# A change to a kernel

A Trainium2 kernel in raw Bass. Each change is traced through the code before it is run; then its result is given, and at the end why.

## The inputs

From the reference program:

~~~python
D_MODEL = 1024
BATCH = 1
SEQ = 256
DEPTH = 1
HEAD_DIM = 64
MOBA_HEADS = 8
MOBA_WIDTH = MOBA_HEADS * HEAD_DIM
MOBA_BLOCK = 256
MOBA_TOPK = 3
MOBA_Q_CHUNK = 16
DIFF_HEADS = 4
DIFF_QK_DIM = HEAD_DIM
DIFF_V_DIM = 2 * HEAD_DIM
DIFF_WIDTH = DIFF_HEADS * DIFF_V_DIM
MIX_WIDTH = MOBA_WIDTH + DIFF_WIDTH
IN_SPLITS = (MOBA_WIDTH, MOBA_WIDTH, MOBA_WIDTH,
             DIFF_HEADS * 2 * DIFF_QK_DIM, DIFF_HEADS * 2 * DIFF_QK_DIM, DIFF_WIDTH)
IN_COLS = sum(IN_SPLITS)
ATTN_Q_BLOCK = 128
ROPE_THETA = 10000.0
EPS = 1e-6
NEG_INF = -1e30
PEER_HEADS = 8
PEER_NKEYS = 128
PEER_EXPERTS = PEER_NKEYS * PEER_NKEYS
PEER_DK = 256
PEER_HALF = PEER_DK // 2
PEER_TOPK = 16
PEER_TOK_CHUNK = 128
MEM_LEN = 256
N_BRANCH = 3
MIX_W = D_MODEL // 2
CONV_K = 3
SB_HEADS = 8
SB_HEAD_DIM = MIX_W // SB_HEADS
SB_BLOCK = 128
RET_HEADS = 4
RET_HEAD_DIM = MIX_W // RET_HEADS
RET_CHUNK = 128
XA_HEADS = 4
XA_HEAD_DIM = D_MODEL // XA_HEADS
D_FF = 4 * D_MODEL
ROPE_BASE = 10000.0
def setup_inputs(seed=0):
    out = dict(first_inputs(seed))
    for name, value in second_inputs(seed + 1).items():
        if name != "x":
            out[name + "_2"] = value
    return out
def setup_inputs(seed=0):
    import zlib
    import numpy as np
    out = dict(_drawn_inputs(seed))
    spreads = {}
    factors = {'attn_norm': 3.49,
     'q_norm_moba': 6.968,
     'k_norm_moba': 8.0,
     'q_norm_diff': 8.0,
     'k_norm_diff': 8.0,
     'lambda_k1': 183.936,
     'lambda_q2': 7.039,
     'lambda_k2': 8.0,
     'moba_out_gain': 7.491,
     'diff_out_gain': 8.0,
     'ffn_norm': 8.0,
     'norm_mix_g_2': 3.257,
     'b_gate_2': 8.0,
     'conv_b_2': 7.764,
     'ret_norm_g_2': 8.0,
     'norm_xa_g_2': 8.0,
     'norm_mem_g_2': 8.0,
     'norm_mlp_g_2': 16.607,
     'final_g_2': 21.632,
     'lambda_q1': 64.0}
    for name, (base, spread) in spreads.items():
        noise = np.random.default_rng([zlib.crc32(name.encode()), seed]).standard_normal(out[name].shape)
        drawn = base * np.exp(spread * noise) if base else spread * noise
        out[name] = __import__('jax').numpy.asarray(drawn.astype(out[name].dtype))
    for name, factor in factors.items():
        out[name] = (out[name] * factor).astype(out[name].dtype)
    return out
~~~

## The kernel

This version passes the check below. Parts that the changes do not touch are left out, as marked.

~~~python
from contextlib import ExitStack
import numpy as np
import concourse.bass as bass
from concourse import mybir
F32 = mybir.dt.float32
F32R = mybir.dt.float32r
U32 = mybir.dt.uint32
ALU = mybir.AluOpType
ACT = mybir.ActivationFunctionType
AX = mybir.AxisListType.X
P = 128
D = 1024
KT = D // P
T = 256
TT = T // P
EPS = 1e-6
NEG = -1e30
LAMBDA_INIT = 0.2
RING = 4
CHUNK = 1024
SC = 384
PEER_H, PEER_K, NKEY = 8, 16, 128
EXPERTS = NKEY * NKEY
UNITS = TT * PEER_H
SLOTS = UNITS * PEER_K
# ... lines 26 to 33 stand in the diff
FIRST = {}
N_CHUNKS = 0
for _name, _n in STREAM:
    FIRST[_name] = N_CHUNKS
    N_CHUNKS += _n
C1 = {}
_c = 0
for _name, _n in [("ident", 128), ("iota", 128), ("g_attn", 8), ("g_ffn", 8), ("g_mix", 8), ("g_mem", 8),
# ... lines 42 to 56 left out
    _c += _n
N_C3 = _c
LAST = {_name: FIRST[_name] + _n - 1 for _name, _n in STREAM}
BEFORE = {"ffn": "w_out", "mix": "query", "xa": "w_o", "mlp": "xo", "final": "mlp_down"}
HALVES = {"mix": [(0, 0), (1, 0), (0, 1), (1, 1)]}
# ... lines 62 to 67 stand in the diff
        order.append((key, chunk))
    def norm(name):
        for g in range(4):
            add((name, "hT", g))
    def natural(name, n_cols, kc, first):
        for n in range(n_cols):
            for t in range(TT):
                early = name in BEFORE.values() and n == n_cols - 1 and t == 0
                add((name, n, t), None if early else first + (n + 1) * kc - 1)
    def transposed(name, n, first):
        for c in range(n):
            add((name, c), first + 2 * c + 1)
    norm("attn")
    natural("w_in", 6, 4, FIRST["w_in"])
    norm("mem")
    for g in range(4):
        for half in range(2):
            add(("qkT", g, half))
    for step in range(12 + 4):
        for keys, _, _ in memory_work(step):
            for key, chunk in keys:
                add(key, chunk)
# ... lines 90 to 95 left out
            add(("pv", step - 4))
    for keys, _, _ in memory_work(16):
        for key, chunk in keys:
            add(key, chunk)
    for g in range(4):
# ... lines 101 to 114 stand in the diff
    for w in range(2):
        for hp in range(2):
            add(("rT", w, hp))
    for h in range(8):
        add(("z", h))
    transposed("in_conv", 6, FIRST["in_conv"])
    for h in range(4):
        add(("rs", h))
    for c in range(6):
        add(("in_gate", c), FIRST["in_gate"] + 2 * c + 1)
# ... lines 125 to 128 left out
    for c in range(6, 12):
        add(("in_gate", c), FIRST["in_gate"] + 2 * c + 1)
# ... lines 131 to 136 left out
    for n in range(3):
        for c in range(2):
            for half in range(2):
                add(("branch", n, c, half), FIRST["branch"] + 4 * n + 2 * c + half)
    natural("w_o", 2, 4, FIRST["w_o"])
    norm("xa")
    transposed("xq", 4, FIRST["xq"])
    for h in range(4):
        add(("xs", h))
# ... lines 146 to 149 left out
            add(("xo_h", h - 1))
    natural("xo", 2, 4, FIRST["xo"])
    norm("mlp")
    transposed("mlp_up", 16, FIRST["mlp_up"])
    natural("mlp_down", 2, 16, FIRST["mlp_down"])
    table, results, last = {}, 0, -1
    for n, (key, chunk) in enumerate(order):
        last = chunk if chunk is not None else last
        results += chunk is None
        table[key] = (n, chunk, results, last)
    return table
DVE_CHUNKS = [FIRST["w_in"] + 4 * g + 7 for g in range(4)]
def sums_before(name, t):
    count = sum(len(HALVES.get(m, "tt")) for m in NORMS[:NORMS.index(name)])
    if name not in HALVES:
        return count + t + 1
    return count + 1 + max(i for i, (_, tile) in enumerate(HALVES[name]) if tile == t)
# ... lines 167 to 169 left out
def memory_work(step):
    return [([((name, n), FIRST[name] + 2 * n + 1)] if name == "xk" else
             [((name, n, t), FIRST[name] + 4 * n + 3) for t in range(TT)], name, n)
            for (name, n), at_step in MEMORY_STEPS.items() if at_step == step]
def split_order():
    keys = []
    for name in ("attn", "mem", "mixT", "ffn", "mix", "reT", "sbT", "xa", "xo_h", "mlp"):
# ... lines 177 to 180 left out
    return {key: i + 1 for i, key in enumerate(keys)}
def build(nc, x_in, mem_in, stream, sub_keys, experts, ffn_rows, c1_in, c2_in, c3_in, fg_in, out):
    at = plan()
    with ExitStack() as ctx:
        sems = {}
        def S(name):
            if name not in sems:
                sems[name] = ctx.enter_context(nc.semaphore(name))
            return sems[name]
# ... lines 190 to 198 left out
        ring = tensor("ring", [RING, CHUNK])
        w_hi = tensor("w_hi", [RING, CHUNK], F32R)
        w_lo = tensor("w_lo", [RING, CHUNK], F32R)
# ... lines 202 to 204 left out
        xs = tensor("x_res", [TT, D])
        c1 = tensor("c1", [N_C1])
        stat = tensor("stat", [512])
        diag_mem = tensor("diag", [DIAGS * P])
# ... lines 209 to 216 left out
        slot_loaded = [S(f"slot_loaded{s}") for s in range(RING)]
        bank_evacuated = [S(f"bank_evacuated{b}") for b in range(8)]
        chunk_done, result_done = S("chunk_done"), S("result_done")
        def A(off, n):
            return arena[:, off:off + n]
        def con(name):
            o, n = C1[name]
            return c1[:, o:o + n]
# ... lines 225 to 231 left out
        ident = con("ident")
# ... lines 233 to 237 left out
        xn = tiles(A(0, 2048))
# ... lines 239 to 251 left out
        hd_ss = [stats(16) for _ in range(4)]
        hd_rs = [stats(16) for _ in range(4)]
        nmax, psums, prec = stats(32), stats(32), stats(32)
        lam = stats(8)
        o_ss, o_rs = stats(24), stats(24)
# ... lines 257 to 263 stand in the diff
        top_u = A(14368, 32).bitcast(U32).rearrange("p (w n) -> p w n", w=2)
        top_f = A(14400, 32).rearrange("p (w n) -> p w n", w=2)
        pos_u = A(14432, 16).bitcast(U32)
        half_u = A(14464, 32).bitcast(U32).rearrange("p (w n) -> p w n", w=2)
        half_f = A(14496, 32).rearrange("p (w n) -> p w n", w=2)
# ... lines 269 to 271 left out
        cand = A(14592, 256)
        same = A(14848, 512)
        best_s = A(15360, 256).rearrange("p (u n) -> p u n", u=UNITS)
        expert_u = A(15616, 256).bitcast(U32)
        gates = A(15872, 256)
# ... lines 277 to 283 stand in the diff
        ebuf = A(3072, 8 * SC).rearrange("p (h n) -> p h n", h=8)
        sv, rq, rk, rv, rg = (tiles(A(6144 + 1024 * i, 1024)) for i in (2, 0, 1, 3, 4))
        nat2 = [rq, rk, sv, rv, rg]
        rqr, rkr, rt2 = A(11776, 1024), A(12800, 1024), A(13824, 1024)
# ... lines 288 to 296 left out
        o_c3 = {k: A(a + o - first, n) for k, (o, n) in C3.items()
                for a, first, w in c3_parts if first <= o < first + w}
# ... lines 299 to 310 left out
        def open_bank(pe, key):
            n = at[key][0]
            if n >= 8:
                pe.wait_ge(bank_evacuated[n % 8], n // 8)
            return banks[n % 8]
        def take(eng, key):
            n, chunk, results, _ = at[key]
            if chunk is None:
                eng.wait_ge(result_done, results)
            else:
                eng.wait_ge(chunk_done, chunk + 1)
            return banks[n % 8]
        def evac_sem(key):
            return bank_evacuated[at[key][0] % 8]
        def wait_evacuated(eng, key):
            n = at[key][0]
            eng.wait_ge(bank_evacuated[n % 8], n // 8 + 1)
        def used_by(eng, slot):
            n_tile = PEER_H * PEER_K
            if slot % n_tile == n_tile - 1:
                eng.wait_ge(result_done, at[("y", slot // n_tile, 1)][2])
            else:
                eng.wait_ge(S("slot_used"), slot - slot // n_tile + 1)
        class Own:
            def __init__(self, eng, name):
                self.eng, self.sem, self.n = eng, S(name), 0
            def mark(self, ins):
                ins.then_inc(self.sem, 1)
                self.n += 1
            def sync(self):
                if self.n:
                    self.eng.wait_ge(self.sem, self.n)
# ... lines 343 to 346 left out
        def nat_keys(name):
            if name == "y":
                return [(("y", t, half), t, slice(512 * half, 512 * half + 512))
                        for t in range(TT) for half in range(2)]
            return [((name, n, t), t, slice(512 * n, 512 * n + 512)) for n in range(2) for t in range(TT)]
        ADDED = {"ffn": "w_out", "mix": "y", "xa": "w_o", "mlp": "xo", "final": "mlp_down"}
        seq = {m: i for i, m in enumerate(NORMS)}
# ... lines 354 to 356 left out
        def _(sp):
            for t in range(TT):
                sp.dma_start(xs[:, t, :], x_in[:, t, :]).then_inc(S(f"x_loaded{t}"), 16)
            for c in range(RING):
# ... lines 361 to 363 left out
            with sp.Fori(1, N_CHUNKS // RING) as it:
                for s in range(RING):
                    sp.wait_ge(S("lo_made"), it * RING + (s - RING + 1))
                    sp.dma_start(ring[:, s, :], stream[it * RING + s]).then_inc(slot_loaded[s], 16)
# ... lines 368 to 372 left out
        def _(pe):
            def weight(c, cols):
                return w_hi[:, c % RING, cols], w_lo[:, c % RING, cols]
# ... lines 376 to 381 left out
            def natural(name, kc, n, lhs, first, ready=None):
                out_t = [open_bank(pe, (name, n, t)) for t in range(TT)]
                def pair(i, t):
                    for kk in range(2):
                        k = 2 * i + kk
                        mm = product(out_t[t][:, :], [part[:, t * P:(t + 1) * P] for part in lhs(k)],
                                     weight(first + n * kc + i, slice(kk * 512, (kk + 1) * 512)),
                                     k == 0, k == 2 * kc - 1)
                    return mm
                tail = RING if at[(name, n, 0)][1] is None else 0
                for i in range(kc - tail):
                    wait_weight(first + n * kc + i)
                    if ready:
                        ready(i)
                    for t in range(TT):
                        mm = pair(i, t)
                    mm.then_inc(chunk_done, 1)
                if tail:
                    for i in range(kc - tail, kc):
                        wait_weight(first + n * kc + i)
                        mm = pair(i, 0)
                    mm.then_inc(result_done, 1)
                    for i in range(kc - tail, kc):
                        pair(i, 1).then_inc(chunk_done, 1)
            def transposed_into(out_, c, ready=None):
                for k in range(KT):
                    if ready and k % 2 == 0:
                        ready(k // 2)
                    mm = product(out_, weight(c, slice(k * P, (k + 1) * P)), h_(k), k == 0, k == KT - 1)
                mm.then_inc(chunk_done, 1)
            def transposed(name, pair, ready=None):
                bank = open_bank(pe, (name, pair))
                for j in range(2):
                    c = FIRST[name] + 2 * pair + j
                    wait_weight(c)
                    transposed_into(bank[:, j * T:(j + 1) * T], c, ready if j == 0 else None)
            def turn(key, parts):
                bank = open_bank(pe, key)
                for i, part in enumerate(parts):
                    mm = pe.transpose(bank[:, i * P:(i + 1) * P], part, ident)
                mm.then_inc(result_done, 1)
            def norm(name, src):
                four = [open_bank(pe, (name, "hT", g)) for g in range(4)]
                for t in range(TT):
                    pe.wait_ge(S("xn_ready"), 2 * seq[name] + t + 1)
                    for g in range(4):
                        for i in range(2):
                            k = 2 * g + i
                            mm = pe.transpose(four[g][:, i * T + t * P:i * T + (t + 1) * P],
                                              src[:, t, k * P:(k + 1) * P], ident)
                        if t == TT - 1:
                            mm.then_inc(result_done, 1)
            def normed(name):
                return lambda g: wait_evacuated(pe, (name, "hT", g))
# ... lines 436 to 438 left out
            norm("attn", xn)
            for n in range(6):
                natural("w_in", 4, n, h_, FIRST["w_in"], normed("attn") if n == 0 else None)
            norm("mem", memn)
            for g in range(4):
                pe.wait_ge(S("roped"), g + 1)
                for half in range(2):
                    turn(("qkT", g, half), [proj1[g][:, t, p * P:(p + 1) * P]
                                            for p in (2 * half, 2 * half + 1) for t in range(TT)])
            def score(m):
# ... lines 449 to 452 left out
                bank = open_bank(pe, ("score", m))
                pe.matmul(bank[:, 0:P], qkT[q][r:r + 64, pair, 0:P], qkT[k][r:r + 64, pair, 0:P],
                          start=True, stop=True)
                pe.matmul(bank[:, P:SC], qkT[q][r:r + 64, pair, P:T], qkT[k][r:r + 64, pair, 0:T],
                          start=True, stop=True).then_inc(result_done, 1)
# ... lines 458 to 464 left out
            def attend(key, probs, v, w):
                bank = open_bank(pe, key)
                pe.matmul(bank[:, 0:w], probs[:, 0:P], v[0], start=True, stop=True)
                pe.matmul(bank[:, w:2 * w], probs[:, P:2 * P], v[0], start=True, stop=False)
                pe.matmul(bank[:, w:2 * w], probs[:, 2 * P:SC], v[1], start=False, stop=True)\
                  .then_inc(result_done, 1)
# ... lines 471 to 473 left out
            def memory(step):
                for _, name, n in memory_work(step):
                    if name == "xk":
                        transposed(name, n)
                    else:
                        natural(name, 4, n, h_, FIRST[name])
            for g in range(4):
                normed("mem")(g)
# ... lines 482 to 497 left out
            for n in range(2):
                natural("w_out", 4, n, h_, FIRST["w_out"],
                        (lambda g: wait_evacuated(pe, ("mixT", g))) if n == 0 else None)
            norm("ffn", xn)
            pe.wait_ge(S("subk_loaded"), 16)
            def sub_scores(h):
                wait_evacuated(pe, ("query", h))
                bank = open_bank(pe, ("sub", h))
# ... lines 506 to 533 stand in the diff
            for c in range(4):
                transposed("in_sqk", c)
            for w in range(2):
                pe.wait_ge(S("ret_roped"), w + 1)
                src = tiles((rqr, rkr)[w])
# ... lines 539 to 543 left out
            def score_T(key, kT_, qT_):
                bank = open_bank(pe, key)
                pe.matmul(bank[:, 0:T], kT_[:, 0:P], qT_, start=True, stop=True)
                pe.matmul(bank[:, T:SC], kT_[:, P:T], qT_[:, P:T], start=True, stop=True)\
                  .then_inc(result_done, 1)
# ... lines 549 to 566 left out
            for h in range(8):
                pe.wait_ge(S("softplus_ready"), h // 4 + 1)
                bank = open_bank(pe, ("cum", h))
# ... lines 570 to 573 left out
                pe.matmul(bank[:, T:SC], tri, ebuf[:, h, T:SC], start=True, stop=True).then_inc(result_done, 1)
            for c in range(6, 12):
                transposed("in_gate", c)
            for q in range(2):
                bank = open_bank(pe, ("so", q))
                for i in range(4):
# ... lines 580 to 585 left out
                    mm = pe.matmul(o[:, 64:128], a[:, T:SC], v[1], start=False, stop=True)
                mm.then_inc(result_done, 1)
# ... lines 588 to 595 left out
            for n in range(3):
# ... lines 597 to 599 left out
                for c in range(2):
                    for half in range(2):
                        ch = FIRST["branch"] + 4 * n + 2 * c + half
                        bank = open_bank(pe, ("branch", n, c, half))
                        wait_weight(ch)
                        for dd in range(2):
                            for k in range(4):
                                mm = product(bank[:, dd * T:(dd + 1) * T],
                                             weight(ch, slice(k * 256 + dd * P, k * 256 + (dd + 1) * P)),
                                             (brT[n][:, 0, k, :], brT[n][:, 1, k, :]), k == 0, k == 3)
                        mm.then_inc(chunk_done, 1)
            for n in range(2):
                natural("w_o", 4, n, h_, FIRST["w_o"], (lambda g: pe.wait_ge(S("merged"), g + 1)) if n == 0 else None)
            norm("xa", xn2)
            for c in range(4):
                transposed("xq", c, normed("xa") if c == 0 else None)
# ... lines 616 to 618 left out
            for h in range(4):
                bank = open_bank(pe, ("xs", h))
                for t in range(TT):
                    for kk in range(2):
                        mm = pe.matmul(bank[:, t * T:(t + 1) * T], xqT[:, 2 * h + kk, t * P:(t + 1) * P],
                                       mkT[:, 2 * h + kk, :], start=(kk == 0), stop=(kk == 1))
                mm.then_inc(result_done, 1)
            for step in range(5):
# ... lines 627 to 634 left out
                for dd in range(2):
                    for m in range(2):
                        mm = pe.matmul(bank[:, dd * T:(dd + 1) * T],
                                       mv[:, m, (2 * h + dd) * P:(2 * h + dd + 1) * P], xpT[:, h, m, :],
                                       start=(m == 0), stop=(m == 1))
                mm.then_inc(result_done, 1)
            for n in range(2):
                natural("xo", 4, n, h_, FIRST["xo"], (lambda g: wait_evacuated(pe, ("xo_h", g))) if n == 0 else None)
# ... lines 643 to 649 left out
        def _(act):
            own = Own(act, "act_own")
            made = [0]
            def hi_parts(last):
                while made[0] <= min(last, N_CHUNKS - 1):
                    c = made[0]
                    act.wait_ge(slot_loaded[c % RING], 16 * (c // RING + 1))
                    if c >= RING:
                        act.wait_ge(chunk_done, c - RING + 1)
                    nc.scalar.activation(w_hi[:, c % RING, :], ring[:, c % RING, :], ACT.Copy)\
                      .then_inc(S("hi_made"), 1)
                    made[0] += 1
            def hi_before(key):
                last = at[key][3]
                hi_parts(last + RING - 1 if last >= 0 else 1)
            def copy_out(key, dst, scale=1.0, n=512, last=True, src=None):
                hi_before(key)
                bank = take(act, key)
                ins = nc.scalar.activation(dst, bank[:, 0:n] if src is None else src(bank), ACT.Copy, scale=scale)
                if last:
                    ins.then_inc(evac_sem(key), 1)
            def split_hi(key, dsts, gains=None):
                hi_before(key)
                bank = take(act, key)
                for i, dst in enumerate(dsts):
                    ins = nc.scalar.activation(dst[0], bank[:, i * T:(i + 1) * T], ACT.Copy,
                                               scale=1.0 if gains is None else gains[i])
                ins.then_inc(S("split_hi"), 1)
            def sumsq(name, src, junk, of=range(TT)):
                if name not in HALVES:
                    for t in range(TT):
                        if name == "attn":
                            act.wait_ge(S(f"x_loaded{t}"), 16)
                        nc.scalar.activation(junk[:, t, :], src[:, t, :], ACT.Square,
                                             accum_out=ss[name][:, 0, t:t + 1]).then_inc(S("sumsq"), 1)
                    return
                last = LAST[BEFORE[name]]
                hi_parts(last - 1)
                for i, (n, t) in enumerate(HALVES[name]):
                    if t not in of:
                        continue
                    hi_parts(last - 1 if i < 2 and name != "mix" else last if t == 0 else last + RING - 1)
                    for key, tile, cols in nat_keys(ADDED[name]):
                        if tile == t and cols.start == 512 * n:
                            wait_evacuated(act, key)
                    cols = slice(512 * n, 512 * n + 512)
                    nc.scalar.activation(junk[:, t, cols], src[:, t, cols], ACT.Square,
                                         accum_out=ss[name][:, n, t:t + 1]).then_inc(S("sumsq"), 1)
            def norm_out(name, gcol):
                for g in range(4):
                    ks = (2 * g, 2 * g + 1)
                    split_hi((name, "hT", g), [hT[k] for k in ks], [gcol[:, k:k + 1] for k in ks])
            act.dma_start(c1[:, :], c1_in).then_inc(S("c1_loaded"), 16)
            sumsq("attn", xs, xn)
            act.wait_ge(S("c1_loaded"), 16)
            norm_out("attn", con("g_attn"))
            act.wait_ge(S("lam_sums"), 1)
            nc.scalar.activation(lam[:, 2:4], lam[:, 0:2], ACT.Exp).then_inc(S("lam_exp"), 1)
            for n in range(6):
                for t in range(TT):
# ... lines 710 to 714 left out
                    copy_out(("w_in", n, t), proj1[n][:, t, :])
                if n == 3:
                    act.wait_ge(S("mem_loaded"), 16)
                    sumsq("mem", mem, memn)
            norm_out("mem", con("g_mem"))
            for g in range(4):
                for half in range(2):
                    copy_out(("qkT", g, half), qkT[g][:, 2 * half:2 * half + 2, :])
# ... lines 723 to 728 left out
            def memory_out(step):
                for keys, name, n in memory_work(step):
                    for i, (key, _) in enumerate(keys):
                        piece = n if name == "xk" else 4 + 2 * i + n
                        copy_out(key, stage[piece])
# ... lines 734 to 736 left out
            for step in range(13):
# ... lines 738 to 741 left out
                if step >= 1:
                    u = step - 1
                    copy_out(("pT", u), pT[:, u, :], n=SC)
            memory_out(15)
            hi_parts(LAST["xv"])
            for u in range(4, 12):
                wait_evacuated(act, ("pv", u))
            nc.scalar.activation(xn, att, ACT.Square).then_inc(S("att_squares"), 1)
            memory_out(16)
            act.wait_ge(S("head_gain"), 1)
# ... lines 752 to 768 stand in the diff
                                     bias=neg_best[:, u:u + 1], accum_out=gsum[:, u:u + 1])\
                  .then_inc(S("gate_exps"), 1)
            def weigh(slot):
                act.wait_ge(S("dots"), slot + BATCH)
                g = gelus[:, slot % 16:slot % 16 + BATCH]
                own.link(nc.scalar.activation(g, dots[:, slot:slot + BATCH], ACT.Gelu))
                act.wait_ge(S("gates_ready"), slot // PEER_K + 1)
                for i in range(slot, slot + BATCH):
                    own.mark(nc.scalar.activation(w_slot[:, i % 16:i % 16 + 1], gelus[:, i % 16:i % 16 + 1],
                                                  ACT.Copy, scale=gates[:, i:i + 1]))
                own.sync()
                for i in range(slot, slot + BATCH):
                    if i >= DIAGS:
# ... lines 782 to 797 stand in the diff
            norm_out("mix", con("g_mix"))
            for n in range(5):
                for t in range(TT):
                    copy_out(("in_nat", n, t), nat2[n][:, t, :])
            for c in range(4):
                copy_out(("in_sqk", c), sqkT[:, c // 2, 2 * (c % 2):2 * (c % 2) + 2, :])
            for w in range(2):
                for hp in range(2):
                    copy_out(("rT", w, hp), rT[w][:, 2 * hp:2 * hp + 2, :])
            for q in range(2):
                hi_parts(LAST["in_sqk"] + RING + 2 * q)
# ... lines 809 to 812 left out
            for c in range(6):
                copy_out(("in_conv", c), cv[:, c // 2, 2 * (c % 2):2 * (c % 2) + 2, :])
            def sigmoid_gate(c):
                hi_before(("in_gate", c))
                bank = take(act, ("in_gate", c))
                for i in range(2):
                    j = 2 * c + i
                    ins = nc.scalar.activation(gate[:, j // KT, j % KT, :], bank[:, i * T:(i + 1) * T], ACT.Sigmoid,
                                               bias=con("b_gate")[:, j:j + 1])
# ... lines 822 to 826 left out
            for h in range(4):
                copy_out(("ro", h), o_ret[:, :, h * P:(h + 1) * P], n=2 * P,
# ... lines 829 to 834 left out
            for q in range(2):
                copy_out(("so", q), o_stick[:, :, 256 * q:256 * q + 256].rearrange("p t (h d) -> p t h d", h=4),
                         src=lambda bank: bank[:, :].rearrange("p (h t d) -> p t h d", h=4, t=TT))
            for g in range(2):
                ks = (2 * g, 2 * g + 1)
                split_hi(("reT", g), [(re_hl[:, 0, k, :], re_hl[:, 1, k, :]) for k in ks],
                         [con("g_ret")[:, k:k + 1] for k in ks])
# ... lines 842 to 845 left out
            sumsq("xa", xs, xn2)
            norm_out("xa", con("g_xa"))
            for c in range(4):
                copy_out(("xq", c), xqT[:, 2 * c:2 * c + 2, :])
            for h in range(4):
                hi_before(("xs", h))
                act.wait_ge(S("xmaxes"), h + 1)
                bank = take(act, ("xs", h))
# ... lines 854 to 857 left out
                ins.then_inc(evac_sem(("xs", h)), 1)
            for h in range(5):
                if h < 4:
                    copy_out(("xpT", h), xpT[:, h, :, :])
# ... lines 862 to 864 left out
            sumsq("mlp", xs, xn2)
            norm_out("mlp", con("g_mlp"))
# ... lines 867 to 875 left out
            sumsq("final", xs, xn2)
        @block.gpsimd
        def _(pool):
# ... lines 879 to 883 left out
            def norm_tile(name, t):
                pool.wait_ge(S("sumsq"), sums_before(name, t))
                dst, first = rstd[name][:, t:t + 1], ss[name][:, 0, t:t + 1]
                if name in HALVES:
                    own.link(nc.gpsimd.tensor_scalar(first, first, 1.0 / D, EPS, ALU.mult, ALU.add))
                    own.link(nc.gpsimd.tensor_scalar(dst, ss[name][:, 1, t:t + 1], 1.0 / D, first, ALU.mult, ALU.add))
                else:
                    own.link(nc.gpsimd.tensor_scalar(dst, first, 1.0 / D, EPS, ALU.mult, ALU.add))
                nc.gpsimd.tensor_tensor(dst, dst, minus_half[:, 0:1], ALU.pow).then_inc(S("rstd"), 1)
            def norm(name):
                if name in BEFORE:
                    lo_parts(LAST[BEFORE[name]])
                norm_tile(name, 0)
                if name in BEFORE:
                    lo_parts(LAST[BEFORE[name]] + RING - 2)
                norm_tile(name, 1)
            made = [0]
            def lo_part(slot, c):
                pool.wait_ge(S("hi_made"), c + 1)
                nc.gpsimd.tensor_tensor(w_lo[:, slot, :], ring[:, slot, :], w_hi[:, slot, :].bitcast(F32),
                                        ALU.subtract).then_inc(S("lo_made"), 1)
            def lo_parts(last):
                last = min(last, N_CHUNKS - 1)
                while made[0] <= last:
                    loops = (last + 1 - made[0]) // RING
                    if made[0] % RING == 0 and loops > 1 and made[0] > max(DVE_CHUNKS):
                        with pool.Fori(made[0] // RING, made[0] // RING + loops) as it:
                            for s in range(RING):
                                lo_part(s, it * RING + s)
                        made[0] += RING * loops
                    elif made[0] in DVE_CHUNKS:
                        pool.wait_ge(S("lo_by_dve"), DVE_CHUNKS.index(made[0]) + 1)
                        nc.gpsimd.memset(lo_mark, 0.0).then_inc(S("lo_made"), 1)
                        made[0] += 1
                    else:
                        lo_part(made[0] % RING, made[0])
                        made[0] += 1
            own.link(nc.gpsimd.memset(minus_half, -0.5))
            norm("attn")
            for g in range(4):
                lo_parts(FIRST["w_in"] + 4 * (g + 1) - 1 + RING + 1)
                pool.wait_ge(S("head_sums"), g + 1)
                rsqrt(hd_rs[g], hd_ss[g], 1.0 / 64, S("head_rstd"))
            norm("mem")
            lo_parts(LAST["xv"])
            pool.wait_ge(S("att_sums"), 2)
# ... lines 930 to 949 stand in the diff
                gather(slot)
            norm_tile("mix", 1)
            lo_parts(FIRST["in_gate"] + 11 + RING + 4)
            pool.wait_ge(S("ret_sums"), 1)
# ... lines 954 to 957 left out
        def _(dve):
            own = Own(dve, "dve_own")
            v = nc.vector
            def split_lo(key, dsts, gains=None):
                bank = take(dve, key)
                dve.wait_ge(S("split_hi"), split_at[key])
                for i, dst in enumerate(dsts):
                    b = bank[:, i * T:(i + 1) * T]
                    if gains is None:
# ... lines 967 to 982 left out
            def add(key, t, cols):
                v.tensor_tensor(xs[:, t, cols], xs[:, t, cols], take(dve, key)[:, :], ALU.add)\
                 .then_inc(evac_sem(key), 1)
            def add_and_scale(name, finish):
                keys = {(cols.start // 512, t): (key, t, cols) for key, t, cols in nat_keys(ADDED[name])}
                for i, part in enumerate(HALVES[name]):
# ... lines 989 to 994 left out
            norm("attn", xs, xn, con("g_attn"))
# ... lines 996 to 1004 left out
            for g, (o, w) in enumerate([(0, 1), (64, 1), (128, 2), (256, 2)]):
# ... lines 1006 to 1014 left out
            own.mark(v.tensor_copy(ghead[:, 0:4], con("g_heads")[:, 0:4]))
            own.sync()
            v.tensor_scalar(ghead[:, 4:8], con("g_heads")[:, 4:8], 1.0 - LAMBDA_INIT, None, ALU.mult)\
# ... lines 1018 to 1021 left out
            for g in range(4):
                c = DVE_CHUNKS[g]
                dve.wait_ge(S("hi_made"), c + 1)
                v.tensor_tensor(w_lo[:, c % RING, :], ring[:, c % RING, :], w_hi[:, c % RING, :].bitcast(F32),
# ... lines 1026 to 1094 left out
            v.tensor_reduce(o_ss[:, 0:16].rearrange("p (t h) -> p t h", t=TT),
                            xn[:, :, 0:512].rearrange("p t (h n) -> p t h n", n=64), AX, ALU.add)\
             .then_inc(S("att_sums"), 1)
            v.tensor_reduce(o_ss[:, 16:24].rearrange("p (t h) -> p t h", t=TT),
                            xn[:, :, 512:1024].rearrange("p t (h n) -> p t h n", n=128), AX, ALU.add)\
# ... lines 1100 to 1111 left out
            add_and_scale("ffn", lambda t: scaled("ffn", t, xs, xn))
            norm_low("ffn", con("g_ffn"))
            dve.wait_ge(S("gain_loaded"), 16)
            for t in range(TT):
                own.mark(v.tensor_tensor(xn[:, t, :], xn[:, t, :], gain_rows, ALU.mult))
# ... lines 1117 to 1123 left out
            def select(u):
                t, h = u // PEER_H, u % PEER_H
                wait_evacuated(dve, ("sub", h))
                own.sync()
                for w in range(2):
                    top16(scores[:, h, t, w, :], top_s[:, w, :], top_u[:, w, :])
# ... lines 1130 to 1142 left out
                for w in range(2):
                    own.mark(v.tensor_tensor(same[:, 256 * w:256 * w + 256].rearrange("p (k a) -> p k a", k=16),
                                             half_f[:, w, :].unsqueeze(2).to_broadcast([P, 16, 16]),
                                             con("iota")[:, 0:16].unsqueeze(1).to_broadcast([P, 16, 16]),
# ... lines 1147 to 1154 left out
                v.scalar_tensor_tensor(expert_u[:, 16 * u:16 * u + 16], slot_i[:, 0, :], float(NKEY), slot_i[:, 1, :],
                                       ALU.mult, ALU.add).then_inc(S("experts_ready"), 1)
            def finish_gates(u):
                dve.wait_ge(S("gate_exps"), u + 1)
                own.link(v.reciprocal(grec[:, u:u + 1], gsum[:, u:u + 1]))
                g = gates[:, 16 * u:16 * u + 16]
                v.tensor_scalar(g, g, grec[:, u:u + 1], None, ALU.mult).then_inc(S("gates_ready"), 1)
            def dot(slot):
                b = slot % GATHERS
                dve.wait_ge(S(f"rows_landed{b}"), 16 * (slot // GATHERS + 1))
                if slot >= 2:
                    dve.wait_ge(S("dots"), slot - 1)
                v.tensor_tensor_reduce(out=dot_junk[slot % 2], in0=xn[:, slot // (PEER_H * PEER_K), :], in1=rows_buf[b][:, 0:D],
                                       scale=1.0, scalar=0.0, op0=ALU.mult, op1=ALU.add,
                                       accum_out=dots[:, slot:slot + 1]).then_inc(S("dots"), 1)
            mix = {(cols.start // 512, t): (key, t, cols) for key, t, cols in nat_keys("y")}
            def mix_add(t):
                for n in range(2):
                    add(*mix[n, t])
            def mix_scale(t):
                for n in range(2):
                    wait_evacuated(dve, mix[n, t][0])
                scaled("mix", t, xs, xn)
# ... lines 1178 to 1181 left out
            for u in range(UNITS):
                for k in range(PEER_K):
                    if k == PEER_K // 2 and u + 2 < UNITS:
                        select(u + 2)
                    if k == PEER_K // 2 and u == PEER_H:
                        mix_add(0)
                    dot(u * PEER_K + k)
                if u + 2 < UNITS:
                    finish_gates(u + 2)
                if u == PEER_H + 1:
# ... lines 1192 to 1194 left out
            norm_low("mix", con("g_mix"))
# ... lines 1196 to 1198 left out
            for w, (src, dst) in enumerate(((rq, rqr), (rk, rkr))):
# ... lines 1200 to 1230 left out
            cw, cb = con("conv_w"), con("conv_b")
# ... lines 1232 to 1279 left out
            for n in range(3):
                for c in range(2):
                    for half in range(2):
# ... lines 1283 to 1291 left out
                        else:
                            wait_evacuated(dve, ("in_gate", (n * KT + k) // 2))
                            wait_evacuated(dve, ("branch", n - 1, c, half))
# ... lines 1295 to 1310 left out
            for h in range(4):
                wait_evacuated(dve, ("xs", h))
# ... lines 1313 to 1352 left out
def shape_constants():
    i = np.arange(P)
    f = np.float32
    diag = np.where(i[None, :] <= i[:, None], f(0), f(NEG))
# ... lines 1357 to 1375 left out
    cut = [w_in[:, h * i:h * i + h] for i in (0, 1, 3, 4, 2, 5)]
# ... lines 1377 to 1399 left out
        np.eye(P, dtype=f), rows(np.arange(P, dtype=f)), columns(a["attn_norm"]), columns(a["ffn_norm"]),
# ... lines 1401 to 1424 left out
~~~

## The check

Each version is built for the chip and then run in the instruction-level simulator with its race detector on. The run must end, and the outputs must be finite and agree with the reference within bounds. A version can fail by a data race, a semaphore race, a deadlock, NaN or inf, wrong values, a read of memory that it has not written, or a refusal by the build. The simulator fills memory that was never written with NaN and refuses most reads of bytes that still belong to an earlier tile.

## Change 1, to the kernel above

~~~diff
--- before.py
+++ after.py
@@ -26,8 +26,9 @@
 BATCH = 4
 GATHERS = 13
 DIAGS = 8
-FIRST_LO = 10
-FIRST_GATHERS = 8
+EARLY = 9
+EARLY_STEPS = 4
+LO_FIRST = 6
 STREAM = [("w_in", 24), ("xk", 8), ("xv", 8), ("w_out", 8), ("query", 16),
           ("in_nat", 20), ("in_sqk", 8), ("in_conv", 12), ("in_gate", 24), ("branch", 12), ("w_o", 8),
           ("xq", 8), ("xo", 8), ("mlp_up", 32), ("mlp_down", 32)]
@@ -62,6 +63,14 @@
 for _name in ("ffn", "xa", "mlp", "final"):
     HALVES[_name] = [(0, 0), (0, 1), (1, 0), (1, 1)]
 NORMS = ["attn", "mem", "ffn", "mix", "xa", "mlp", "final"]
+QUERY_ORDER = [("query", 0), ("sub", 0), ("query", 1)]
+for _h in range(2, PEER_H):
+    QUERY_ORDER += [("query", _h), ("sub", _h - 1)]
+QUERY_ORDER.append(("sub", PEER_H - 1))
+FIRST_STEP = QUERY_ORDER.index(("query", PEER_H - EARLY_STEPS + 1))
+STEP_SLOTS = {QUERY_ORDER.index(("query", PEER_H - EARLY_STEPS + 1 + _i)): range(4 * _i, 4 * _i + 4)
+              for _i in range(EARLY_STEPS - 1)}
+STEP_SLOTS[len(QUERY_ORDER) - 1] = range(4 * EARLY_STEPS - 4, 4 * EARLY_STEPS)
 def plan():
     order = []
     def add(key, chunk=None):
@@ -101,14 +110,13 @@
         add(("mixT", g))
     natural("w_out", 2, 4, FIRST["w_out"])
     norm("ffn")
-    for h in range(PEER_H + 1):
-        if h < PEER_H:
-            add(("query", h), FIRST["query"] + 2 * h + 1)
-        if h > 0:
-            add(("sub", h - 1))
-    for t in range(TT):
-        for half in range(2):
-            add(("y", t, half))
+    for step, (kind, h) in enumerate(QUERY_ORDER):
+        if step == FIRST_STEP:
+            for half in range(2):
+                add(("y", 0, half))
+        add((kind, h), FIRST["query"] + 2 * h + 1 if kind == "query" else None)
+    for half in range(2):
+        add(("y", 1, half))
     norm("mix")
     natural("in_nat", 5, 4, FIRST["in_nat"])
     transposed("in_sqk", 4, FIRST["in_sqk"])
@@ -257,7 +265,7 @@
         ghead = stats(8)
         gain_rows = A(2048, 1024)
         dot_junk = [A(2048, 1024), A(3072, 1024)]
-        queryT = A(4096, 4096).rearrange("p (h w t) -> p h w t", h=8, w=2)
+        queryT = A(4096, 1024).rearrange("p (h w t) -> p h w t", h=2, w=2)
         subk = A(8192, 2048).rearrange("p (j n) -> p j n", j=16)
         scores = A(10240, 4096).rearrange("p (h t w n) -> p h t w n", h=8, t=TT, w=2)
         top_s = A(14336, 32).rearrange("p (w n) -> p w n", w=2)
@@ -277,7 +285,7 @@
         dots = A(16128, 256)
         neg_best, gsum, grec = stats(UNITS), stats(UNITS), stats(UNITS)
         diag = diag_mem[:, :].rearrange("p (b n) -> p b n", b=DIAGS)
-        rows_buf = [A(16384 + 2048 * i, 2048) for i in range(8)] + [A(4096 + 2048 * i, 2048) for i in range(3)] \
+        rows_buf = [A(16384 + 2048 * i, 2048) for i in range(8)] + [A(6144, 2048), A(4096, 2048), A(8192, 2048)] \
             + [late_rows[:, 2048 * i:2048 * i + 2048] for i in range(2)]
         assert len(rows_buf) == GATHERS
         z2 = A(0, 8 * SC).rearrange("p (h n) -> p h n", h=8)
@@ -506,28 +514,33 @@
                 for t in range(TT):
                     for w in range(2):
                         i = 2 * t + w
-                        mm = pe.matmul(bank[:, i * P:(i + 1) * P], queryT[:, h, w, t * P:(t + 1) * P],
+                        mm = pe.matmul(bank[:, i * P:(i + 1) * P], queryT[:, h % 2, w, t * P:(t + 1) * P],
                                        subk[:, 2 * h + w, :], start=True, stop=True)
                 mm.then_inc(result_done, 1)
-            for h in range(PEER_H + 1):
-                if h < PEER_H:
-                    transposed("query", h, normed("ffn") if h == 0 else None)
-                if h > 0:
-                    sub_scores(h - 1)
-            for t in range(TT):
-                y_banks = [open_bank(pe, ("y", t, half)) for half in range(2)]
-                n_tile = PEER_H * PEER_K
-                for i in range(n_tile):
-                    slot = t * n_tile + i
+            y_banks = {}
+            def add_slots(slots):
+                for slot in slots:
+                    t, i = divmod(slot, PEER_H * PEER_K)
+                    if i == 0:
+                        y_banks[t] = [open_bank(pe, ("y", t, half)) for half in range(2)]
+                    last = i == PEER_H * PEER_K - 1
                     pe.wait_ge(S("diag_made"), slot + 1)
                     for half in range(2):
-                        mm = pe.matmul(y_banks[half][:, :], diag[:, slot % DIAGS, :],
+                        mm = pe.matmul(y_banks[t][half][:, :], diag[:, slot % DIAGS, :],
                                        rows_buf[slot % GATHERS][:, D + 512 * half:D + 512 * half + 512],
-                                       start=(i == 0), stop=(i == n_tile - 1))
-                        if i == n_tile - 1:
+                                       start=(i == 0), stop=last)
+                        if last:
                             mm.then_inc(result_done, 1)
-                    if i < n_tile - 1:
+                    if not last:
                         mm.then_inc(S("slot_used"), 1)
+            for step, (kind, h) in enumerate(QUERY_ORDER):
+                if step in STEP_SLOTS:
+                    add_slots(STEP_SLOTS[step])
+                if kind == "query":
+                    transposed("query", h, normed("ffn") if h == 0 else None)
+                else:
+                    sub_scores(h)
+            add_slots(range(4 * EARLY_STEPS, SLOTS))
             norm("mix", xn)
             for n in range(5):
                 natural("in_nat", 4, n, h_, FIRST["in_nat"], normed("mix") if n == 0 else None)
@@ -752,17 +765,11 @@
             for g in range(4):
                 ks = (2 * g, 2 * g + 1)
                 split_hi(("mixT", g), [hT[k] for k in ks], [ghead[:, k:k + 1] for k in ks])
-            sumsq("ffn", xs, xn)
-            norm_out("ffn", con("g_ffn"))
             act.wait_ge(S("kv_parked"), 16 * 8)
             act.dma_start(subk, sub_keys).then_inc(S("subk_loaded"), 16)
             act.dma_start(gain_rows, ffn_rows).then_inc(S("gain_loaded"), 16)
-            for h in range(PEER_H + 1):
-                if h < PEER_H:
-                    copy_out(("query", h), queryT[:, h, :, :])
-                if h > 0:
-                    copy_out(("sub", h - 1), scores[:, h - 1, :, :, :])
-            hi_parts(LAST["query"] + RING)
+            sumsq("ffn", xs, xn)
+            norm_out("ffn", con("g_ffn"))
             def gate_exps(u):
                 act.wait_ge(S("gate_args"), u + 1)
                 nc.scalar.activation(gates[:, 16 * u:16 * u + 16], best_s[:, u, :], ACT.Exp,
@@ -782,16 +789,27 @@
                         used_by(act, i - DIAGS)
                     nc.scalar.activation(diag[:, i % DIAGS, :], ident, ACT.Copy,
                                          scale=w_slot[:, i % 16:i % 16 + 1]).then_inc(S("diag_made"), 1)
-            for u in range(UNITS):
-                if u == 0:
-                    for first in range(2):
-                        gate_exps(first)
-                for b in range(PEER_K // BATCH):
-                    weigh(u * PEER_K + b * BATCH)
-                    if b == 2 and u + 2 < UNITS:
-                        gate_exps(u + 2)
-                    if u == PEER_H and b == 3:
-                        sumsq("mix", xs, xn, (0,))
+            for step, (kind, h) in enumerate(QUERY_ORDER):
+                if step in STEP_SLOTS:
+                    if step == FIRST_STEP:
+                        for first in range(2):
+                            gate_exps(first)
+                    weigh(STEP_SLOTS[step][0])
+                if kind == "query":
+                    if h >= 2:
+                        wait_evacuated(act, ("sub", h - 2))
+                    copy_out(("query", h), queryT[:, h % 2, :, :])
+                else:
+                    copy_out(("sub", h), scores[:, h, :, :, :])
+            hi_parts(LAST["query"] + RING)
+            gate_exps(2)
+            for slot in range(4 * EARLY_STEPS, SLOTS, BATCH):
+                u, b = slot // PEER_K, slot % PEER_K // BATCH
+                weigh(slot)
+                if b == 2 and u + 2 < UNITS:
+                    gate_exps(u + 2)
+                if u == PEER_H and b == 3:
+                    sumsq("mix", xs, xn, (0,))
             sumsq("mix", xs, xn, (1,))
             for a, first, w in c3_parts:
                 act.dma_start(A(a, w), c3_in[:, first:first + w]).then_inc(S("c3_loaded"), 16)
@@ -930,20 +948,22 @@
             rsqrt(o_rs[:, 0:16], o_ss[:, 0:16], 1.0 / 64, S("att_rstd"))
             rsqrt(o_rs[:, 16:24], o_ss[:, 16:24], 1.0 / 128, S("att_rstd"))
             norm("ffn")
-            lo_parts(FIRST["query"] + FIRST_LO - 1)
+            lo_parts(FIRST["query"] + LO_FIRST - 1)
             def gather(slot):
                 u, b = slot // PEER_K, slot % GATHERS
                 pool.wait_ge(S("experts_ready"), u + 1)
                 if slot >= GATHERS:
                     used_by(pool, slot - GATHERS)
-                elif slot >= 8:
+                elif slot >= EARLY:
                     wait_evacuated(pool, ("sub", PEER_H - 1))
                 nc.gpsimd.indirect_dma_start(
                     out=rows_buf[b], out_offset=None, in_=experts,
                     in_offset=bass.IndirectOffsetOnAxis(ap=expert_u[:, slot:slot + 1], axis=0))\
                   .then_inc(S(f"rows_landed{b}"), 16)
             for slot in range(SLOTS):
-                if slot == FIRST_GATHERS:
+                if 2 <= slot < EARLY:
+                    lo_parts(FIRST["query"] + LO_FIRST + slot - 2)
+                if slot == EARLY:
                     lo_parts(LAST["query"] + RING)
                 if slot == (PEER_H + 2) * PEER_K:
                     norm_tile("mix", 0)
~~~

### Trace

1. Inventory of the diff, in order.
- Constants: `FIRST_LO` and `FIRST_GATHERS` go; `EARLY = 9`, `EARLY_STEPS = 4` and `LO_FIRST = 6` come.
- `QUERY_ORDER`, `FIRST_STEP` and `STEP_SLOTS` are new tables.
- `plan()`: the two `("y", 0, half)` banks move into the query sequence, while the `("y", 1, half)` banks stay after it.
- `queryT` shrinks from 4096 to 1024 columns, two heads deep.
- `rows_buf[8..10]` become A(6144), A(4096) and A(8192).
- PE: `sub_scores` indexes `h % 2`; the y matmuls become `add_slots`, part of them interleaved.
- ACT: the two DMAs move ahead of `sumsq("ffn")`; `gate_exps` and `weigh` are interleaved with the query copies.
- Pool: gathers before slot 9 alternate with low parts; gathers from slot 9 wait for the last `sub`.

2. The tables by hand. `QUERY_ORDER` is 0 q0, 1 s0, 2 q1, 3 q2, 4 s1, 5 q3, 6 s2, 7 q4, 8 s3, 9 q5, 10 s4, 11 q6, 12 s5, 13 q7, 14 s6, 15 s7, so its length is 16. `("query", PEER_H - EARLY_STEPS + 1)` is q5, hence `FIRST_STEP` = 9. `STEP_SLOTS` is {9: 0-3, 11: 4-7, 13: 8-11, 15: 12-15}. PE and ACT handle these slots before the query or sub of the same step.

3. New addresses. `queryT` is now A(4096..5119). `rows_buf[8]` is A(6144..8191), clear of `queryT` and of `subk` at 8192. `rows_buf[9]` covers `queryT` and `rows_buf[10]` covers `subk`. Both have slots of at least 9, and `elif slot >= EARLY: wait_evacuated(pool, ("sub", PEER_H - 1))` gates them. The eight first buffers start at 16384, as before. The gate protects the bytes; whether it can be met at step 13 is the question of step 6.

4. Reuse of `queryT`. The write of head 2 into half 0 follows `wait_evacuated(act, ("sub", 0))`, and ACT's evacuation of s0 comes after PE's matmuls that read half 0. In `QUERY_ORDER` s0 (step 1) precedes q2 (step 3), and s5 (step 12) precedes q7 (step 13). That wait is always met by an earlier ACT instruction, so the two halves are safe.

5. First interleaved trip, step 9. The relative query chunk c of head h is 2h or 2h+1. Pool makes low parts 0..5, then part 6 before gather 2 and part 7 before gather 3. Part 7 needs the high part of chunk 7; ACT's `hi_before(q2)` goes to 5+3 = 8, and it runs at step 3. ACT's `weigh(0)` waits `dots >= 4`, which needs gathers 0..3 and the experts of unit 0, derived from s0. DVE's opening selects stand in lines left out; the printed loop starts with units 0 and 1 already assumed. Nothing printed blocks this trip.
   Step 11: `weigh(4)` waits `dots >= 8`, so gathers 4..7 and low parts 8..11. High part 11 was made at `hi_before(q4)`, which reaches 9+3 = 12. q5 on PE needs parts 10 and 11, which Pool makes before gathers 6 and 7. No cycle appears here.

6. Middle trip, step 13. ACT calls `weigh(8)`, whose first line is `act.wait_ge(S("dots"), slot + BATCH)`, that is `dots >= 12`. DVE increments `dots` once per `dot(slot)`, in order, each after `rows_landed{b}`. Can rows 9, 10 and 11 land by then? Pool issues gather 9 only after `lo_parts(LAST["query"] + RING)` and after `wait_evacuated(pool, ("sub", 7))`.
   - s7 is copied by ACT at step 15, after `weigh(8)` and also after `weigh(12)`, in the same ACT stream. `wait_evacuated` needs count n//8+1 on s7's bank, with one increment per key, so no other key can supply it early.
   - The cycle is: ACT `weigh(8)` → dot 9 → gather 9 → evacuation of s7 → ACT after `weigh(8)`.

7. Does Pool even reach that gate? `lo_parts(LAST["query"] + RING)` goes to relative chunk 15+4 = 19. `lo_part` waits `hi_made` for its chunk. Before step 13 ACT has run `hi_before` for q6 and s5, last chunk 13, so high parts up to 16. Parts 17 and 18 come with `copy_out(("query", 7))`, and part 19 with `hi_parts(LAST["query"] + RING)` after the loop. Pool therefore stops at low part 17, one wait earlier than the gate, and the same ACT wait holds it. Step 6's cycle stands with this nearer link. PE meanwhile waits `diag_made >= 9` in `add_slots(range(8, 12))`, which `weigh(8)` would have produced.

8. Is there an independent obstacle in PSUM? With y(0,0) at position k, the plan continues y(0,1) k+1, q5 k+2, s4 k+3, q6 k+4, s5 k+5, q7 k+6, s6 k+7, s7 k+8. So s7 takes the same bank as y(0,0). `open_bank` makes PE wait until y(0,0) is evacuated. That evacuation is `mix_add(0)` in DVE, after `dot(135)`, whose gather needs slots that PE uses only after s7. This closes a second circle: s7 can never open its bank, even if gathers 9..11 were free.

9. Remaining places. The moved `subk` DMA still follows the `kv_parked` wait. `subk_loaded` is still waited by PE before `sub_scores`, and `gain_loaded` by DVE. `gain_rows` at A(2048..3071) is now loaded ahead of the ffn `sumsq`; its earlier tenants stand partly in left-out lines, so no finding is drawn from that. The y(0) accumulation stays open over the query matmuls but owns its two banks up to s7, so `start=True` elsewhere touches other banks. The Trainium skill's PSUM page confines the clearing by a group's first matmul to the bank that it writes.

10. Weighing. Steps 6 and 7 depend on no timing: ACT, Pool, DVE and PE all stop at slots 8 to 11 on every schedule. Step 8 would stop the kernel again later. No race or stray read is certain before that point. The forecast is a hang, met first at ACT's wait for `dots >= 12`.

Verdict before the run: it deadlocks (chance of passing: 2 in 100).

### Result

The version deadlocked.

~~~text
DeadlockException: Deadlock detected!
simulate(): machine quiescent with 44 timeline(s) still parked — deadlock:
  core 0 I-10790: parked on SemWait { wait: SyncWait { sync_type: semaphore, id: 179, ant_name: Some("rows_landed9"), wait_mode: sem_ge_imm, wait_value: Some(16), wait_reg: None }, receive_overhead_ns: 11 }
  core 0 I-12700: parked on SemWait { wait: SyncWait { sync_type: semaphore, id: 118, ant_name: Some("lo_made"), wait_mode: sem_ge_reg, wait_value: None, wait_reg: Some("SP_tmp_80") }, receive_overhead_ns: 0 }
  core 0 I-1567: parked on SemWait { wait: SyncWait { sync_type: semaphore, id: 128, ant_name: Some("diag_made"), wait_mode: sem_ge_imm, wait_value: Some(5), wait_reg: None }, receive_overhead_ns: 29 }
  core 0 I-6653: parked on SemWait { wait: SyncWait { sync_type: semaphore, id: 113, ant_name: Some("result_done"), wait_mode: sem_ge_imm, wait_value: Some(72), wait_reg: None }, receive_overhead_ns: 8 }
[cut]
~~~

## Trying a fix

PE's `diag_made` >= 5 is slot 4, so the stop is at step 11, before the trace's `weigh(8)`. The `result_done` >= 72 wait is most likely ACT's copy of `("sub", 4)`. The change lists both `("y", 0, half)` keys ahead of that key, and `results += chunk is None` counts them first, but PE raises them only at slot 127. `weigh(4)` is never reached. The same slip hits every later sub. DVE's `rows_landed9` shows the next fault, steps 6 to 8: slots 8 to 15 need rows gated on `("sub", 7)`, and its bank is y(0,0)'s. A repair can number results in completion order and, with the gathers gated as they are, weigh early only slots whose rows land early: two batches. `gate_exps(2)` must then go, because slot 8's pass makes it.

~~~diff
--- before.py
+++ after.py
@@ -28,5 +28,5 @@
 DIAGS = 8
 EARLY = 9
-EARLY_STEPS = 4
+EARLY_STEPS = 2
 LO_FIRST = 6
 STREAM = [("w_in", 24), ("xk", 8), ("xv", 8), ("w_out", 8), ("query", 16),
@@ -161,8 +161,11 @@
     transposed("mlp_up", 16, FIRST["mlp_up"])
     natural("mlp_down", 2, 16, FIRST["mlp_down"])
+    done = [key for key, chunk in order if chunk is None and key[:2] != ("y", 0)]
+    after = done.index(("sub", PEER_H - 1)) + 1
+    done[after:after] = [("y", 0, half) for half in range(2)]
     table, results, last = {}, 0, -1
     for n, (key, chunk) in enumerate(order):
         last = chunk if chunk is not None else last
-        results += chunk is None
+        results = done.index(key) + 1 if chunk is None else results
         table[key] = (n, chunk, results, last)
     return table
@@ -803,5 +806,4 @@
                     copy_out(("sub", h), scores[:, h, :, :, :])
             hi_parts(LAST["query"] + RING)
-            gate_exps(2)
             for slot in range(4 * EARLY_STEPS, SLOTS, BATCH):
                 u, b = slot // PEER_K, slot % PEER_K // BATCH
~~~

The y banks now open at step 13; s7 lies four places behind y(0,0), so it has another bank. Slots 0 to 7 need gathers 0 to 7 and low parts up to 11, all available before s7. Subs 6 and 7 count before the y results, matching PE's order. Gather 9 follows s7, and `weigh(8)` comes after that copy. The remaining risk is a left-out line that reads the result numbers, or a race later than the old stop. Chance of passing: 84 in 100.

The patched version passed the check.

The run bears out the patch as a whole (not run on a chip); no hunk ran alone. The number 72 rests on left-out lines of `plan()`. That ACT stands at its copy of s4 follows without it: PE is past s4 and lacks slot 4's diagonal, and s4's target is two above what PE has raised. It cures the fault and gives up two of the four early batches: weighing starts at step 13, not 9. "slots 8 to 15 need rows gated" is false for slot 8. "shows the next fault" overreads: the first stop alone parks DVE there. Nothing printed asserts `4 * EARLY_STEPS <= EARLY`, which the early batches need.

## Why change 1 failed

The deciding rule comes from the code: a cumulative count must follow the order in which PE increments it. Before the change, the plan listed the y keys after the last sub, and PE finished each tile's sum there, before any later result, so plan order and signal order agreed. A chip would hang too: the Trainium skill's page on debugging hangs names unsatisfiable semaphore waits as a cause.

The trace in hindsight. The outcome was right, by a wrong first cause: no step compared `result_done` targets with PE's order.

Step 5, "No cycle appears here": ACT never reaches step 11, being held at s4. Step 7, "Pool therefore stops at low part 17": high parts end at 14 when ACT stands at s4, so Pool stops at 15; "the same ACT wait holds it": the wait at s4 does, not the one in `weigh(8)`; "PE meanwhile waits `diag_made >= 9`": PE never gets to those slots. Step 10, "all stop at slots 8 to 11" and "met first at ACT's wait for `dots >= 12`": PE stops at slot 4, and ACT before `weigh(4)`.

The cycles of steps 6 and 8 hold in the code but lie behind this stop; no run reached them. The patched version lacks both: only slots 0 to 7 are weighed before s7, and y(0,0) stands four places before s7, not eight.

To carry over. When results of a long accumulation are planned early but signalled late, recount each cumulative semaphore target from the first point to the second, those of the moved results included, against the producer's real increment order. Do this before tracing longer cycles.
